# A change to a kernel

A Trainium2 kernel in raw Bass. Each change is traced through the code before it is run; then its result is given, and at the end why.

## The inputs

From the reference program:

~~~python
D_MODEL = 1024
BATCH = 1
SEQ = 256
DEPTH = 2
GRID_W = 64
CTX_LEN = 256
HEAD_DIM = 64
N_HEADS_TOTAL = D_MODEL // HEAD_DIM
A_HEADS = N_HEADS_TOTAL // 2
A_KV_HEADS = A_HEADS // 4
A_REP = A_HEADS // A_KV_HEADS
B_HEADS = N_HEADS_TOTAL // 4
C_HEADS = N_HEADS_TOTAL // 4
DIFF_DIM = HEAD_DIM // 2
WIN_H_MAX = 8
WIN_W = 16
Q_BLOCK = 128
FFN_DIM = ((8 * D_MODEL // 3 + 127) // 128) * 128
ROPE_THETA = 10000.0
EPS = 1e-6
IN_SIZES = (A_HEADS * HEAD_DIM, A_KV_HEADS * HEAD_DIM, A_KV_HEADS * HEAD_DIM,
            B_HEADS * HEAD_DIM, B_HEADS * HEAD_DIM, B_HEADS * HEAD_DIM,
            C_HEADS * HEAD_DIM, C_HEADS * HEAD_DIM, C_HEADS * HEAD_DIM)
IN_COLS = A_HEADS * HEAD_DIM + 2 * A_KV_HEADS * HEAD_DIM + 3 * B_HEADS * HEAD_DIM + 3 * C_HEADS * HEAD_DIM
N_META = 16
BLOCK = 128
N_PAD = BLOCK - N_META
FOX_HEADS = 8
FOX_HEAD_DIM = D_MODEL // 16
FOX_WIDTH = FOX_HEADS * FOX_HEAD_DIM
GLA_HEADS = 4
GLA_WIDTH = D_MODEL // 2
GLA_DK = GLA_DV // 2
def setup_inputs(seed=0):
    out = dict(first_inputs(seed))
    for name, value in second_inputs(seed + 1).items():
        if name != "x":
            out[name + "_2"] = value
    return out
def setup_inputs(seed=0):
    import zlib
    import numpy as np
    out = dict(_drawn_inputs(seed))
    spreads = {}
    factors = {'g_norm1': 8.0,
     'gq_a': 8.0,
     'gk_a': 8.0,
     'gq_b': 8.0,
     'gk_b': 8.0,
     'rpb_b': 8.0,
     'gq_c': 8.0,
     'gk_c': 8.0,
     'lambda_q1': 6.446,
     'lambda_k1': 5.477,
     'lambda_q2': 5.983,
     'lambda_k2': 3.208,
     'g_subln': 22.815,
     'g_norm2': 5.505,
     'conv_b': 5.971,
     'g_gla_out_2': 95.966,
     'g_post_ffn1_2': 24.032,
     'g_pre_ffn2_2': 22.549,
     'g_post_ffn2_2': 45.577,
     'w_alpha_up_2': 4.149,
     'b_alpha_2': 8.0,
     'b_f_2': 64.0,
     'g_pre_ffn1_2': 8.0,
     'g_pre_mix_2': 8.0,
     'g_post_mix_2': 26.657}
    for name, (base, spread) in spreads.items():
        noise = np.random.default_rng([zlib.crc32(name.encode()), seed]).standard_normal(out[name].shape)
        drawn = base * np.exp(spread * noise) if base else spread * noise
        out[name] = __import__('jax').numpy.asarray(drawn.astype(out[name].dtype))
    for name, factor in factors.items():
        out[name] = (out[name] * factor).astype(out[name].dtype)
    return out
~~~

## The kernel

This version passes the check below. Parts that the changes do not touch are left out, as marked.

~~~python
import math
from contextlib import ExitStack
import numpy as np
import concourse.bass as bass
from concourse import mybir
F32 = mybir.dt.float32
F32R = mybir.dt.float32r
I32 = mybir.dt.int32
ALU = mybir.AluOpType
ACT = mybir.ActivationFunctionType
AX = mybir.AxisListType
P = 128
D = 1024
KT = D // P
FT = 22
TX = 256
TC = 256
T1 = TX + TC
# ... lines 19 to 22 left out
RING = 4
CH = KT * P
ADA_RING = 8
AHEAD = 3
GROUP = 3
X0 = T1 - TX
X2 = X0 - NMETA
BANK = 512
NADA = 6 * KT
# ... lines 32 to 40 stand in the diff
MIX_DENSE, MIX = 41, 49
FIRST_GV, FIRST_FV, FIRST_FQK, FIRST_GR, FIRST_GATE = 5, 9, 13, 21, 25
Z_AT, DIAG_AT, EDGE_AT, LEV_AT, FOX_AT, GLA_AT, SILU_AT = 4, 6, 9, 10, 16, 18, 31
FOX_PER, FOX_END = (3, 2), (12, 20)
# ... lines 45 to 57 left out
def mix_order():
    tail = [("fox", 0), ("dense", 33), ("fox", 1), ("dense", 34), ("fox", 2), ("dense", 35), ("fox", 3), ("dense", 36),
            ("gla", 0), ("dense", 37), ("gla", 1), ("dense", 38), ("dense", 39), ("gla", 2), ("dense", 40), ("gla", 3)]
    return [("dense", i) for i in range(33)] + tail
def first_chunk(j):
    return KT * (j % 2) + j // 2
class Step:
    def __init__(self, i, k, unroll):
        self.i, self.k, self.unroll, self.j = i, k, unroll, i * unroll + k
    def over(self, base, d):
        return self.i * (self.unroll // d) + (base + self.k) // d
def steps(eng, n, unroll, peel=0, tail=0):
    turns = n // unroll
    if turns - peel < 2:
        peel = turns
    for i in range(peel):
        for k in range(unroll):
            yield Step(i, k, unroll)
    if turns > peel:
        with eng.Fori(peel, turns - tail) as i:
            for k in range(unroll):
                yield Step(i, k, unroll)
        for i in range(turns - tail, turns):
            for k in range(unroll):
                yield Step(i, k, unroll)
    for k in range(n - turns * unroll):
        yield Step(turns, k, unroll)
# ... lines 85 to 87 left out
def plan():
# ... lines 89 to 98 left out
    stages, n0, g0 = {}, 0, 0
    for name, source, n, tiles in spec:
        stages[name] = Stage(name, source, n, tiles, n0, g0)
# ... lines 102 to 111 left out
def build_program(nc, io):
    stages, n_chunks = plan()
    row, n_rows = vector_rows()
    ctx = ExitStack()
    with ctx:
        top = [0]
        def sb(name, shape, dtype=F32, at=None):
            size = 4 * int(np.prod(shape[1:]))
            size = -(-size // 32) * 32
            if at is None:
                at = top[0]
                top[0] += size
            return nc.alloc_sbuf_tensor_at(name, [P] + list(shape[1:]), dtype, offset=base + at)
        slab_bytes = 212832
        slab = ctx.enter_context(nc.sbuf_tensor("slab", [P, slab_bytes // 4], F32))
        base = nc.sbuf_base - slab_bytes if nc.sbuf_base >= slab_bytes else 0
        xT = sb("xT", [P, KT, T1])
        h_at = top[0]
        hH = sb("hH", [P, KT, T1], F32R)
        hL = sb("hL", [P, KT, T1], F32R)
        raw = sb("raw", [P, RING, CH])
        wh = sb("wh", [P, RING, CH], F32R)
        wl = sb("wl", [P, RING, CH], F32R)
# ... lines 135 to 138 left out
        mod = sb("mod", [P, NADA, 2])
# ... lines 140 to 147 left out
        arena = top[0]
        actH = sb("actH", [P, FT, T1], F32R)
        actL = sb("actL", [P, FT, T1], F32R)
# ... lines 151 to 154 left out
        top[0] = ffn_top
# ... lines 156 to 158 left out
        top[0] = arena
        nh32 = sb("nh32", [P, KT, T1])
        top[0] = ffn_top + 4 * 2 * T1
        nsq = sb("nsq", [P, 2, T1])
        nrstd = sb("nrstd", [P, 2, T1])
# ... lines 164 to 176 stand in the diff
        qkL = nc.alloc_sbuf_tensor_at("qkL", [P, 13, T1], F32R, offset=base + top[0])
        qk = sb("qk", [P, 13, T1])
        swapH = sb("swapH", [P, T1], F32R)
# ... lines 180 to 182 left out
        csum = nc.alloc_sbuf_tensor_at("csum", [P, T1], F32, offset=base + top[0])
# ... lines 184 to 188 left out
        ada_rest = nc.alloc_sbuf_tensor_at("ada_rest", [P, 2, CH], F32, offset=base + top[0])
        ada_raw = nc.alloc_sbuf_tensor_at("ada_raw", [P, ADA_RING, CH], F32, offset=base + arena + 4 * KT * T1)
        assert arena + 4 * (KT * T1 + ADA_RING * CH) <= probs_at
# ... lines 192 to 194 left out
        top[0] = probs_at
# ... lines 196 to 204 left out
        top[0] = shared_top
        c_wide = sb("c_wide", [P, 2, 512])
        c_sums = sb("c_sums", [P, 2, 2 * NADA])
        fold = sb("fold", [P, 64])
        assert top[0] <= slab_bytes, top[0]
        top[0] = arena
        actH2 = sb("actH2", [P, FT, T2], F32R)
        actL2 = sb("actL2", [P, FT, T2], F32R)
# ... lines 213 to 221 left out
        top[0] = keep
        foxHL = nc.alloc_sbuf_tensor_at("foxHL", [P, 8, T2], F32R, offset=base + keep)
        qk2 = sb("qk2", [P, 12, T2])
        glaH = nc.alloc_sbuf_tensor_at("glaH", [P, 4, T2], F32R, offset=base + top[0])
        glaL = nc.alloc_sbuf_tensor_at("glaL", [P, 4, T2], F32R, offset=base + top[0] + 16 * T2)
# ... lines 227 to 232 left out
        top[0] = arena
# ... lines 234 to 241 left out
        assert arena + merged <= top[0] - 4 * T2 and top[0] <= arena + 4 * FT * T2
# ... lines 243 to 250 left out
        edge = nc.alloc_sbuf_tensor_at("edge", [P, 4, 2, P], F32, offset=base + top[0])
# ... lines 252 to 255 left out
        top[0] = fox_at
# ... lines 257 to 262 left out
        top[0] = max(mix_top, norm2_top, shared_top)
        assert top[0] <= slab_bytes, top[0]
        ps = ctx.enter_context(nc.psum_tensor("ps", [P, 8, BANK], F32))
        def sem(name):
            return ctx.enter_context(nc.semaphore(name))
        raw_loaded = [sem(f"raw_loaded{s}") for s in range(RING)]
        ada_loaded = [sem(f"ada_loaded{s}") for s in range(ADA_RING)]
        ada_rest_loaded = [sem(f"ada_rest_loaded{s}") for s in range(2)]
        weights_loaded = [sem(f"weights_loaded{slot}") for slot in range(2)]
# ... lines 272 to 278 stand in the diff
        ada_row_ready = sem("ada_row_ready")
        ada_turned = sem("ada_turned")
        h_split = sem("h_split")
# ... lines 282 to 348 left out
        actH_ready = sem("actH_ready")
# ... lines 350 to 414 left out
        before = None
# ... lines 416 to 493 left out
        def head_tiles(l):
            tq = T1 if l == 0 else TX
# ... lines 496 to 514 left out
        S = stages
# ... lines 516 to 526 left out
        def _(sp):
            sp.dma_start(rows_in[:], io["rows"].rearrange("(g p) c -> p g c", p=P)).then_inc(rows_loaded, 16)
            for j in range(ADA_FIRST):
                if j >= ADA_RING:
                    sp.wait_ge(ada_used, j - ADA_RING + 1)
                if j == RAW_AT:
                    for c in range(EARLY):
                        sp.wait_ge(l_split, c + 1)
                        sp.dma_start(raw[:, c, :], io["w_qk"][0, KT + c]).then_inc(raw_loaded[c], 16)
                sp.dma_start(ada_raw[:, j % ADA_RING, :], io["w_ada"][0, first_chunk(j)]).then_inc(ada_loaded[j % ADA_RING], 16)
            for st in stages.values():
                w = io[st.source[0]][st.source[1]]
                first = st.source[2] if len(st.source) > 2 else 0
                down = st.name.startswith("down")
                for s in steps(sp, st.n, 12 if down else RING):
                    if st.n0 == 0 and s.j < EARLY:
                        continue
                    slot = (st.n0 + s.k) % RING
                    sp.wait_ge(l_split, st.n0 + s.j + 1)
                    if down:
                        part = s.k % 3
# ... lines 548 to 552 left out
                    sp.dma_start(raw[:, slot, 0:size], src).then_inc(raw_loaded[slot], 16)
# ... lines 554 to 559 left out
        def _(pool):
            pool.dma_start(ident[:], io["ident"]).then_inc(tables_loaded, 16)
            for half in range(2):
                ks = slice(KT // 2 * half, KT // 2 * (half + 1))
                for dst, name in ((xT[:, ks, X0:T1], "xT"), (xT[:, ks, 0:TC], "ctxT")):
                    pool.dma_start(dst, io[name].rearrange("(k p) t -> p k t", p=P)[:, ks]).then_inc(x_loaded[half], 16)
            for l in range(2):
# ... lines 567 to 571 left out
                def attention_tables():
                    pool.dma_start(band[:], io["band"]).then_inc(attn_tables, 16)
                    for qt in range(2):
                        for r in range(2):
                            first = 3 - (2 * qt + r)
                            pool.dma_start(bias_b[64 * r:64 * r + 64, qt].rearrange("p h (k c) -> p h k c", c=64),
                                           io["rpb"][l, :, :, first:first + 4, :]).then_inc(attn_tables, 16)
# ... lines 579 to 582 left out
                pool.dma_start(blocks[:], io["blocks"]).then_inc(head_tables, 16)
                pool.dma_start(rope[:], io["rope"]).then_inc(head_tables, 16)
                if l == 0:
                    for j in range(ADA_FIRST, NADA):
                        if j >= ADA_FIRST + 2:
                            pool.wait_ge(ada_used, j - 1)
                        pool.dma_start(ada_rest[:, j % 2, :], io["w_ada"][0, j]).then_inc(ada_rest_loaded[j % 2], 16)
# ... lines 590 to 601 left out
                                                  ALU.mult)
                    last.then_inc(pair_scaled, 1)
                if l == 0:
# ... lines 605 to 631 stand in the diff
                pool.wait_ge(y_ready, y_tiles[f"down1_{l}"] + 8)
                for dst, name in ((mask[:, T2 - P:T2], "causal"), (lmask[:], "lmask"), (wal[32:48], "wal%d" % l)):
                    src = io["w_alpha"][l].rearrange("r (t c) -> r t c", c=P) if name.startswith("wal") else io[name]
# ... lines 635 to 644 left out
        def _(pe):
# ... lines 646 to 649 left out
            def tile_w(slot, t):
                return wh[:, slot, t * P:(t + 1) * P], wl[:, slot, t * P:(t + 1) * P]
            def first_group(st, high, low, base, src=(hH, hL), lo=0, T=T2, ks=range(KT)):
                tiles = [((st.n0 + c) % RING, (st.g0 + c) % 4) for c in range(GROUP)]
                for c, (slot, bank) in enumerate(tiles):
                    pe.wait_ge(l_split, RING + st.n0 + c + 1)
                    pe.wait_ge(bank_free[bank], (st.g0 + c) // 4 + 1)
                for k in ks:
                    pe.wait_ge(high, base + k + 1)
                    for slot, bank in tiles:
                        w_h, w_l = tile_w(slot, k)
                        pe.matmul(ps[:, bank, lo:T], w_h, src[0][:, k, lo:T], start=k == 0, stop=False)
                        pe.matmul(ps[:, bank, lo:T], w_l, src[0][:, k, lo:T], start=False, stop=False)
                    pe.wait_ge(low, base + k + 1)
                    for slot, bank in tiles:
                        last = pe.matmul(ps[:, bank, lo:T], tile_w(slot, k)[0], src[1][:, k, lo:T], start=False, stop=k == KT - 1)
                        if k == KT - 1:
                            last.then_inc(chunk_used, 1)
            def feature_major(st, T, src=(hH, hL), peel=0, after=None, skip=0, mid=None, lo=0):
                for s in steps(pe, st.n, RING, peel=max(peel, skip > 0)):
                    if isinstance(s.j, int) and s.j < skip:
                        continue
                    slot, bank = (st.n0 + s.k) % RING, (st.g0 + s.k) % 4
                    pe.wait_ge(l_split, RING + st.n0 + s.j + 1)
                    pe.wait_ge(bank_free[bank], s.over(st.g0, 4) + 1)
                    for k in range(KT):
                        last = product(ps[:, bank, lo:T], *tile_w(slot, k), src[0][:, k, lo:T], src[1][:, k, lo:T],
                                       k == 0, k == KT - 1)
                        if mid and isinstance(s.j, int) and s.j == skip and k == 5:
# ... lines 679 to 682 left out
            def token_major(st, tiles, hook):
                for i, (j, w) in enumerate(groups(st)):
                    slot, banks = (st.n0 + j) % RING, [(st.g0 + j + i) % 4 for i in range(w)]
# ... lines 686 to 688 left out
                    for t, t0 in enumerate(tiles):
                        out = ps[:, banks[t // 2 if w == 2 else 0], (t % (4 // w)) * w * P:(t % (4 // w) + 1) * w * P]
                        for k in range(KT):
                            b_h, b_l = wh[:, slot:slot + w, k * P:(k + 1) * P], wl[:, slot:slot + w, k * P:(k + 1) * P]
# ... lines 693 to 696 left out
            def ada_chunk(bank, t, chunk, pad):
                for k in range(KT):
                    j = 32 * (k % 4)
                    last = pe.matmul(ps[j:j + 32, bank, t * P:(t + 1) * P], pad[:, k, :], chunk[:, k * P:(k + 1) * P],
                                     start=k < 4, stop=k >= 4)
                last.then_inc(ada_used, 1)
            def turn_rows(bank, g, rows):
                for t in range(4):
                    last = pe.matmul(ps[:, bank, bass.ds(g * 8 + 2 * t, 2)], rows[:, t * P:(t + 1) * P], ada_sel[:],
                                     start=True, stop=True)
                last.then_inc(ada_turned, 1)
            def widen(s):
# ... lines 709 to 711 left out
                for v in range(2):
                    for j in range(4):
                        last = pe.transpose(ps[:, 4 + 2 * v, j * P:(j + 1) * P], c_turn[:, v, j, :], ident[:])
# ... lines 715 to 721 stand in the diff
            def down(st, T, src, p0, lo=0):
                for s in steps(pe, st.n, 12):
                    slot, bank, part = (st.n0 + s.k) % RING, (st.g0 + s.k // 3) % 4, s.k % 3
                    pe.wait_ge(l_split, RING + st.n0 + s.j + 1)
                    if part == 0:
                        pe.wait_ge(bank_free[bank], s.i + (st.g0 + s.k // 3) // 4 + 1)
                    for k in range(DOWN_PARTS[part]):
                        kk = 8 * part + k
                        if s.k < 3 and (kk == 0 or kk >= FT - 2):
                            pe.wait_ge(actL_ready, p0 + (FT - 2 if kk == 0 else kk + 1))
                        last = product(ps[:, bank, lo:T], *tile_w(slot, k), src[0][:, kk, lo:T], src[1][:, kk, lo:T],
                                       kk == 0, kk == FT - 1)
# ... lines 734 to 744 left out
            def pair_attention(l):
# ... lines 746 to 785 left out
                n, tq = len(run), T1 if l == 0 else TX
# ... lines 787 to 818 left out
            for l in range(2):
                tq = T1 if l == 0 else TX
# ... lines 821 to 823 left out
                else:
                    pe.wait_ge(silu_c_ready, 1)
                    for j in range(ADA_FIRST):
                        g, slot = j // 4, j % ADA_RING
                        if j % 4 == 0 and g >= 2:
                            pe.wait_ge(ada_row_ready, g - 1)
                        pe.wait_ge(ada_loaded[slot], 16 * (j // ADA_RING + 1))
# ... lines 831 to 885 left out
                for i in range(GROUP, N_HEADT):
                    st, s, bank, (_, _, _, _, T) = head_chunk(l, i)
                    slot = (st.n0 + s.j) % RING
# ... lines 889 to 921 left out
            def mix(l):
                st, n = S[f"mix_{l}"], norms["pre_mix", l]
                def dense(ci):
                    kind, di = ORDER[ci]
                    slot = (st.n0 + ci) % RING
# ... lines 927 to 1093 left out
            for l in range(2):
                def ffn(which):
                    n = norms[f"pre_ffn{which}", l]
                    up, dn = f"up{which}_{l}", f"down{which}_{l}"
# ... lines 1098 to 1111 left out
        def _(act):
# ... lines 1113 to 1117 left out
            def split(st, s, ahead=AHEAD):
                base = st.n0 + ahead
                if isinstance(s.j, int) and base + s.j >= n_chunks:
                    return
                slot = (base + s.k) % RING
                act.wait_ge(raw_loaded[slot], s.over(base, RING) * 16 + 16)
                act.wait_ge(chunk_used, base + s.j + 1)
                act.activation(wh[:, slot, :], raw[:, slot, :], ACT.Copy).then_inc(h_split, 1)
# ... lines 1126 to 1131 left out
            def modulated(n):
                base = 8 * split_before[n.idx]
                for k in range(KT):
                    act.wait_ge(t_ready, base + k + 1)
# ... lines 1136 to 1144 left out
            def gained(n, k):
                act.activation(hH[:, k, n.lo:T2], xs(k, n.lo), ACT.Copy, scale=col(n.which, n.layer, k)).then_inc(hh_ready, 1)
# ... lines 1147 to 1164 left out
            def pair_attention(l):
                tq = T1 if l == 0 else TX
                csq = rtmp[:, 0].rearrange("p a t -> p (a t)")[:, 0:tq]
                crs = rtmp[:, 1].rearrange("p a t -> p (a t)")[:, 0:tq]
                def copy_even(st):
# ... lines 1170 to 1172 left out
                    act.activation(probsT[:, st.g % 2, 0, 0:st.nk], ps[:, 4, 0:st.nk], ACT.Copy).then_inc(even_copied, 1)
                def round_pair(st):
                    act.wait_ge(pair_pv, st.g + 1)
                    act.activation(hH[:, st.p, 0:tq], ps[:, st.bank, 0:tq], ACT.Copy).then_inc(pair_h, 1)
                def squares(st):
# ... lines 1178 to 1181 left out
                    act.activation(csq, ps[:, st.bank, 0:tq], ACT.Square).then_inc(diff_sq, 1)
# ... lines 1183 to 1185 left out
                for i in range(n + 7):
                    if 3 <= i < n + 3:
                        copy_even(run[i - 3])
                    if 7 <= i < n + 7 and run[i - 7].last and run[i - 7].diff:
                        st = run[i - 7]
                        act.wait_ge(diff_ms, 2 * l + st.idx + 1)
                        act.activation(crs, ps[:, st.bank, 0:tq], ACT.Ln, bias=eps_col[:]).then_inc(diff_ln, 1)
# ... lines 1193 to 1203 left out
                    if 8 <= i and i - 8 < n and run[i - 8].last and run[i - 8].diff:
                        st = run[i - 8]
                        act.wait_ge(diff_n, 2 * l + st.idx + 1)
                        act.activation(hH[:, st.p, 0:tq], csum[:, 0:tq], ACT.Copy).then_inc(diff_h, 1)
            def silus(st, p0, lo):
                def round_act(s, back, j):
                    act.wait_ge(act32_ready, p0 + j + 1)
                    act.activation(actH2[:, bass.ds(j, 1), lo:].rearrange("p a t -> p (a t)"), act32b[:, back % 2, lo:],
                                   ACT.Copy).then_inc(actH_ready, 1)
                for s in steps(act, st.n, RING, peel=1):
# ... lines 1214 to 1216 left out
                    pair = s.over(0, 2)
                    if s.k % 2 == 0:
                        act.wait_ge(bank_free[bank], s.over(st.g0, 4) + 2)
# ... lines 1220 to 1223 left out
            def values_to_sbuf(st, dst, tiles, after):
                for which, (j, w) in enumerate(groups(st)):
# ... lines 1226 to 1228 left out
                    for i in range(w):
                        bank, t0, tn = (st.g0 + j + i) % 4, i * 2, min(4 // w, tiles - i * 2)
                        act.activation(dst[:, t0:t0 + tn, j * P:(j + w) * P],
                                       ps[:, bank, 0:tn * w * P].rearrange("p (t c) -> p t c", c=w * P),
                                       ACT.Copy).then_inc(bank_free[bank], 1)
                    after(which)
            def mix(l):
# ... lines 1236 to 1241 left out
                def merged(j):
                    for t in (2 * j, 2 * j + 1):
                        act.wait_ge(merge_y, 8 * l + t + 1)
                        act.activation(actH2[:, t, lo:], y2[:, t, lo:], ACT.Copy).then_inc(merge_h, 1)
                for ci in range(MIX):
# ... lines 1247 to 1264 left out
                    if 0 <= i < 8:
# ... lines 1266 to 1268 left out
                        act.activation(dst[:, 1:3, j * P:(j + 1) * P],
                                       ps[:, 2 + i % 2, P:3 * P].rearrange("p (t c) -> p t c", c=P),
                                       ACT.Copy).then_inc(vt_copied, 1)
# ... lines 1272 to 1330 left out
                    if u:
                        act.wait_ge(fox_max, u.g + 1)
                        for c in range(2):
                            w = sp[0:u.m, u.i % 3, c, 0:u.nk]
                            last = act.activation(w, w, ACT.Exp, bias=hmax[0:u.m, u.i % 2, c:c + 1], scale=-1.0,
                                                  accum_out=hsum[0:u.m, u.i % 4, c:c + 1])
                        last.then_inc(fox_exp, 1)
                    p, rest = divmod(ci - FOX_AT - 3 - FOX_PER[l], FOX_PER[l])
                    if 0 <= p < 4 and rest == 0:
                        act.wait_ge(fox_pv, 12 * l + FOX_PER[l] * (p + 1))
                        act.activation(foxHL[:, p, lo:], ps[:, 6, lo:T2], ACT.Copy).then_inc(fox_h, 1)
# ... lines 1342 to 1344 left out
                    if ci == SILU_AT + 2:
                        act.wait_ge(gla_m, l + 1)
                        act.wait_ge(fox_pv, FOX_END[l])
                        act.activation(glaH[:, :, lo:], gsb[:, :, lo:], ACT.Copy).then_inc(gla_h, 1)
# ... lines 1349 to 1351 left out
            act.activation(silu_first[:, :, 0:2], silu_c[:], ACT.Copy).then_inc(silu_c_ready, 1)
            for l in range(2):
# ... lines 1354 to 1365 left out
                tq = T1 if l == 0 else TX
# ... lines 1367 to 1378 left out
                def head_high(i):
# ... lines 1380 to 1383 left out
                    act.activation(qkH[:, t, 0:T], qk[:, t, 0:T], ACT.Copy).then_inc(qk_high, 1)
# ... lines 1385 to 1392 left out
                for i in range(N_HEADT):
# ... lines 1394 to 1398 left out
                    if i == 2:
                        act.activation(qk[:, t, 0:T], ps[:, bank, 0:T], ACT.Copy).then_inc(bank_free[bank], 1)
# ... lines 1401 to 1408 left out
                    act.activation(qk[:, t, 0:T], ps[:, bank, 0:T], ACT.Copy).then_inc(bank_free[bank], 1)
                    for t in SUMS.get(i, ())[i == 3:]:
                        head_root(t)
                    for t in TURNS.get(i, ()):
# ... lines 1413 to 1425 stand in the diff
                    if s.j:
                        act.wait_ge(*after_tile(S[f"out{l}"], s.j - 1))
                        square(n, s.j - 1)
                    if l == 0 and s.j == 0:
# ... lines 1430 to 1437 stand in the diff
                modulated(n)
                st = S[f"up{l}"]
                p0 = pair0[f"up{l}"]
                def round_act(back, j):
# ... lines 1442 to 1448 stand in the diff
                    wait_tile(st, s)
                    if part == 0 and not (isinstance(pair, int) and pair < 2):
                        act.wait_ge(act32_ready, p0 + pair - 1)
                    tap, b = row["conv_w", l] + 44 + FT * part, row["conv_b", l] + FT * part
                    act.activation(conv[:, r, part, 0:tq], ps[:, bank, 0:tq], ACT.Identity,
                                   bias=cols[:, bass.ds(pair + b, 1)],
                                   scale=cols[:, bass.ds(pair + tap, 1)]).then_inc(conv_mid, 1)
                    if part == 1:
                        if not (isinstance(pair, int) and pair == 0):
# ... lines 1458 to 1465 stand in the diff
                if l == 1:
                    act.wait_ge(meta_loaded, 16)
                for s in steps(act, 24, 12, peel=2):
                    split(st, s)
                    if s.k % 3 == 2:
                        t = s.j // 3
                        act.wait_ge(*after_tile(st, t))
                        if l:
# ... lines 1474 to 1481 stand in the diff
            for l in range(2):
                def ffn(which):
                    up, dn = f"up{which}_{l}", f"down{which}_{l}"
                    lo = norms[f"pre_ffn{which}", l].lo
                    silus(S[up], pair0[up], lo)
                    act.preload_act_table_set("natural_log_exp_and_others")
                    st = S[dn]
                    for s in steps(act, st.n, 12, peel=2 * (st.n0 + st.n == n_chunks)):
                        split(st, s)
                        if s.k % 3 == 2:
                            bank = (st.g0 + s.k // 3) % 4
                            wait_tile(st, s)
                            tile = bass.ds(s.over(0, 3), 1)
                            act.activation(nsq2[:, tile, lo:].rearrange("p a t -> p (a t)"), ps[:, bank, lo:T2],
                                           ACT.Square, scale=D ** -0.5).then_inc(sq_ready, 1)
                            act.activation(y2[:, tile, lo:].rearrange("p a t -> p (a t)"), ps[:, bank, lo:T2], ACT.Copy,
# ... lines 1498 to 1502 left out
                def one(buf, first=0):
                    return lambda s: buf[:, bass.ds(s.j + first, 1), lo:].rearrange("p a t -> p (a t)")
# ... lines 1505 to 1509 left out
                for s in steps(act, st.n, RING):
# ... lines 1511 to 1514 left out
                    act.activation(one(y2)(s), ps[:, bank, lo:T2], ACT.Copy,
                                   scale=gains2[:, l, 1, bass.ds(s.j, 1)]).then_inc(bank_free[bank], 1)
# ... lines 1517 to 1525 left out
        def _(dve):
# ... lines 1527 to 1531 left out
            def split(st, s, ahead=AHEAD):
                base = st.n0 + ahead
                if isinstance(s.j, int) and base + s.j >= n_chunks:
                    return
                slot = (base + s.k) % RING
                dve.wait_ge(h_split, base + s.j + 1)
# ... lines 1538 to 1586 left out
            def last_norm(p):
                dve.wait_ge(root_ready, p.idx + 1)
                rstd = p.rstd.unsqueeze(1).to_broadcast([P, 2, TX])
# ... lines 1590 to 1609 left out
            def shifted(n, k):
                base = 8 * split_before[n.idx]
                dve.wait_ge(t_ready, base + k + 1)
                dve.wait_ge(hh_ready, base + k + 1)
# ... lines 1614 to 1618 left out
            def norm(n, before_scale=None):
                if before_scale:
                    before_scale()
                dve.wait_ge(root_ready, n.idx + 1)
                for k in range(KT + 1):
                    if k < KT:
# ... lines 1625 to 1634 stand in the diff
                    bank = (st.g0 + (s.k // 3 if per == 3 else s.k)) % 4
                    wait_tile(st, s)
                    segs = ((0, TX, 0, X0), (TX, TC, 1, 0)) if T == T1 else ((0, TX, 0, X0),)
                    for t0, tn, c, x0 in segs:
                        x = xT[:, bass.ds(t, 1), x0:x0 + tn].rearrange("p a t -> p (a t)")
                        g = mod[:, bass.ds(t + gate, 1), c:c + 1].rearrange("p a c -> p (a c)")
                        last = dve.scalar_tensor_tensor(x, ps[:, bank, t0:t0 + tn], g, x, ALU.mult, ALU.add)
                    last.then_inc(bank_free[bank], 1)
                    then(t)
                dve.drain()
                dve.sem_inc(x_ready, 8)
# ... lines 1646 to 1649 left out
            def pair_attention(l):
                tq = T1 if l == 0 else TX
                crs = rtmp[:, 1].rearrange("p a t -> p (a t)")[:, 0:tq]
                run = pair_steps(l)
                n = len(run)
                for i in range(n + 7):
                    if 9 <= i and i - 9 < n and run[i - 9].last and run[i - 9].diff:
                        st = run[i - 9]
                        dve.wait_ge(diff_h, 2 * l + st.idx + 1)
                        dve.tensor_tensor(hL[:, st.p, 0:tq], csum[:, 0:tq], hH[:, st.p, 0:tq].bitcast(F32),
# ... lines 1660 to 1672 left out
                    if 5 <= i < n + 5 and run[i - 5].last and not run[i - 5].diff:
                        st = run[i - 5]
                        dve.wait_ge(pair_h, 6 * l + st.idx - 1)
                        dve.tensor_tensor(hL[:, st.p, 0:tq], ps[:, st.bank, 0:tq], hH[:, st.p, 0:tq].bitcast(F32),
                                          ALU.subtract).then_inc(pair_l, 1)
                    if 8 <= i and i - 8 < n and run[i - 8].last and run[i - 8].diff:
                        st = run[i - 8]
                        dve.wait_ge(diff_rs, 2 * l + st.idx + 1)
                        dve.scalar_tensor_tensor(csum[:, 0:tq], csum[:, 0:tq], qgain[:, l, 6:7], crs, ALU.mult,
                                                 ALU.mult).then_inc(diff_n, 1)
            def mix(l):
# ... lines 1684 to 1706 left out
                def decays(lev):
                    b = 1 << lev
                    dve.wait_ge(xlev_ready, 8 * l + lev + 1)
                    for c0, n in spans(lev):
                        lo, up = halves(cb[:], c0, n, b)
# ... lines 1712 to 1874 left out
            def last_rest(t):
# ... lines 1876 to 1908 left out
            for l in range(2):
                def modulation(t0, t1, groups):
                    dve.wait_ge(ada_turned, ADA_GROUPS + 1 if l else groups)
                    products = ps[:, 7, 2 * t0:2 * t1].rearrange("p (t c) -> p t c", c=2)
# ... lines 1913 to 1931 left out
                def first_modulation(g):
                    dve.wait_ge(ada_turned, g + 1)
                    pair, r, gain = slice(2 * g, 2 * g + 2), row["b_ada", 0], row["g_norm1", 0] + 2 * g
# ... lines 1935 to 1985 left out
                for i in range(N_HEADT):
# ... lines 1987 to 1998 left out
                    if i == N_HEADT - 1:
                        dve.wait_ge(attn_tables, 16 * 5 * (l + 1))
                        for qt in range(2):
                            v = bias_b[:, qt]
                            last = dve.tensor_tensor(v, v, band[:].unsqueeze(1).to_broadcast([P, 4, TX]), ALU.min)
# ... lines 2004 to 2021 left out
                if l == 0:
                    modulation(ADA_FIRST, NADA, ADA_GROUPS)
                pair_attention(l)
                if l == 0:
                    for v in range(2):
                        tiles_of = silu_c[:].rearrange("p (s j) c -> p c j s", s=2)[:, v]
                        last = dve.tensor_copy(c_turn[:, v].rearrange("p j (s f) -> p j s f", s=2),
                                               tiles_of.unsqueeze(3).to_broadcast([P, 4, 2, 64]))
                    last.then_inc(c_turn_ready, 1)
                    dve.tensor_reduce(fold[:], ident[:].rearrange("p (s f) -> p f s", s=2), AX.X, ALU.add).then_inc(fold_ready, 1)
                tq = T1 if l == 0 else TX
                def in_out(t):
                    if t >= 2:
                        add_square(norms["n2", l])
# ... lines 2036 to 2042 stand in the diff
                segs = tq // TX
                def rest_act(back, j):
                    dve.wait_ge(actH_ready, p0 + j + 1)
# ... lines 2046 to 2052 stand in the diff
                    g = 2 * p0 + s.j
                    dve.wait_ge(conv_mid, g + 1)
                    w0 = row["conv_w", l] + FT * part
                    y = conv[:, r, part, 0:tq].rearrange("p (s t) -> p s t", s=segs)
                    v = ps[:, bank, 0:tq].rearrange("p (s t) -> p s t", s=segs)
                    dve.scalar_tensor_tensor(y[:, :, 1:TX], v[:, :, 0:TX - 1], cols[:, bass.ds(pair + w0, 1)],
                                             y[:, :, 1:TX], ALU.mult, ALU.add).then_inc(conv_tap, 1)
                    dve.wait_ge(conv_tap, g + 1)
# ... lines 2061 to 2076 stand in the diff
            for l in range(2):
                for i, (name, f) in enumerate((("g_post_ffn1_2", 0.5), ("g_post_mix_2", 1.0), ("g_post_ffn2_2", 0.5))):
                    r = row[name, l]
                    last = dve.tensor_scalar(gains2[:, l, i, :], cols[:, r:r + KT], f, None, ALU.mult)
            link(last)
            dve.wait_ge(root_ready, norms["pre_ffn1", 0].idx + 1)
            for l in range(2):
                def ffn(which):
                    st = S[f"up{which}_{l}"]
                    p0 = pair0[st.name]
                    rstd, lo = norms[f"pre_ffn{which}", l].rstd, norms[f"pre_ffn{which}", l].lo
                    def rest_act(back, j):
                        dve.wait_ge(actH_ready, p0 + j + 1)
                        one = (slice(None), bass.ds(j, 1), slice(lo, T2))
# ... lines 2091 to 2093 left out
                    for s in steps(dve, st.n, RING, peel=1):
                        if not presplit(st, s, st):
                            split(st, s)
                        pair = s.over(0, 2)
# ... lines 2098 to 2103 left out
                        if not (isinstance(pair, int) and pair < 2):
                            dve.wait_ge(actL_ready, p0 + pair - 1)
                        dve.tensor_tensor(act32b[:, r, lo:], ps[:, bank, lo:T2], rstd,
                                          ALU.mult).then_inc(bank_free[bank], 1)
                        if not (isinstance(pair, int) and pair == 0):
                            rest_act(s.k // 2 + 1, pair - 1)
                        dve.wait_ge(bank_free[bank], s.over(st.g0, 4) + 2)
                        dve.wait_ge(silu_ready, p0 + pair + 1)
                        dve.tensor_tensor(act32b[:, r, lo:], act32b[:, r, lo:], silu2[:, r, lo:], ALU.mult).then_inc(act32_ready, 1)
                    rest_act(FT - 1, FT - 1)
                    for s in steps(dve, 24, 12, peel=2):
                        if s.j == 23:
                            add_square(norms[f"post_ffn{which}", l])
                        split(S[f"down{which}_{l}"], s)
# ... lines 2118 to 2212 left out
    for which in (1, 2):
# ... lines 2214 to 2216 left out
def kernel(**inputs):
# ... lines 2218 to 2221 left out
    arrays, io = {}, {}
    for name, a in {**laid_out(given), **constant_tables()}.items():
        a = np.ascontiguousarray(a)
        arrays[f"in_{name}"] = a
        io[name] = nc.dram_tensor(f"in_{name}", a.shape, mybir.dt.from_np(a.dtype), kind="ExternalInput").ap()
    io["out"] = nc.dram_tensor("out_x", (D, TX), F32, kind="ExternalOutput").ap()
# ... lines 2228 to 2230 left out
~~~

## The check

Each version is built for the chip and then run in the instruction-level simulator with its race detector on. The run must end, and the outputs must be finite and agree with the reference within bounds. A version can fail by a data race, a semaphore race, a deadlock, NaN or inf, wrong values, a read of memory that it has not written, or a refusal by the build. The simulator fills memory that was never written with NaN and refuses most reads of bytes that still belong to an earlier tile.

## Change 1, to the kernel above

~~~diff
--- before.py
+++ after.py
@@ -32,9 +32,8 @@
 ADA_FIRST = 2 * KT
 EARLY = 3
 RAW_AT = 8
-SUM_OUT, SUM_UP = 3, 18
-SUM_EARLY = SUM_OUT + 3 * SUM_UP // 2 + 1
-SUM_DOWN = [j for j in range(24) if j % 3 < 2 or j == 2]
+SUM_OUT, SUM_UP = (2, 3, 5, 6), 20
+SUM_EARLY = len(SUM_OUT) + SUM_UP
 DOWN_PARTS = (8, 8, 6)
 TILES2 = ((0, 16), (16, 128), (144, 128))
 GLA_LEVELS = 7
@@ -164,13 +163,13 @@
         assert top[0] <= first_top
         top[0] = arena
         c_turn = sb("c_turn", [P, 2, 4, P])
-        top[0] = arena + 4 * T1 * SUM_UP
+        top[0] = arena + 4 * T1 * (FT - 4)
+        products_a = sb("products_a", [P, 4, 512])
+        top[0] = arena + 4 * T1 * (2 * FT - 4)
         weights_a = sb("weights_a", [P, 2, CH])
-        top[0] = arena + 4 * T1 * (FT + SUM_UP)
-        products_a = sb("products_a", [P, 2, 2, 512])
         assert top[0] == ffn_top
         weights_b = nc.alloc_sbuf_tensor_at("weights_b", [P, 2, CH], F32, offset=base + h_at)
-        products_b = nc.alloc_sbuf_tensor_at("products_b", [P, 2, 2, 512], F32, offset=base + h_at + 8 * CH)
+        products_b = nc.alloc_sbuf_tensor_at("products_b", [P, 4, 512], F32, offset=base + h_at + 8 * CH)
         top[0] = arena
         rows_in = sb("rows_in", [P, n_rows // P, P])
         top[0] = arena
@@ -272,7 +271,6 @@
         c_turn_ready = sem("c_turn_ready")
         c_turned = sem("c_turned")
         c_wide_ready = sem("c_wide_ready")
-        c_product = sem("c_product")
         c_summed = sem("c_summed")
         fold_ready = sem("fold_ready")
         ada_used = sem("ada_used")
@@ -605,27 +603,13 @@
                     pool.wait_ge(pair_pv, PAIR_STEPS[0])
                     for j in range(2):
                         pool.dma_start(weights_a[:, j, :], io["w_ada"][1, j]).then_inc(weights_loaded[j], 16)
-                    pool.wait_ge(c_wide_ready, 2)
-                    for j in range(NADA):
-                        weights, products = (weights_a, products_a) if j < SUM_EARLY else (weights_b, products_b)
-                        pool.wait_ge(weights_loaded[j % 2], 16 * (j // 2 + 1))
-                        for v in range(2):
-                            if j:
-                                pool.wait_ge(c_summed, 2 * (j - 1) + v + 1)
-                            pool.tensor_tensor(products[:, v], weights[:, j % 2, :].rearrange("p (g k) -> p g k", g=2),
-                                               c_wide[:, v].unsqueeze(1).to_broadcast([P, 2, 512]),
-                                               ALU.mult).then_inc(c_product, 1)
-                        loads = range(j + 2, j + 3)
-                        if j + 2 in (SUM_EARLY, SUM_EARLY + 1) or j + 2 >= NADA:
-                            loads = ()
-                        if j + 1 == SUM_EARLY:
-                            up, loads = stages["up0"], range(j + 1, j + 3)
+                    for j in range(2, NADA):
+                        weights = weights_a if j < SUM_EARLY else weights_b
+                        if j == SUM_EARLY:
+                            up = stages["up0"]
                             pool.wait_ge(chunk_used, RING + up.n0 + up.n)
-                        if loads:
-                            pool.wait_ge(c_product, 2 * j + 2)
-                        for i in loads:
-                            pool.dma_start(weights[:, i % 2, :] if i < SUM_EARLY else weights_b[:, i % 2, :],
-                                           io["w_ada"][1, i]).then_inc(weights_loaded[i % 2], 16)
+                        pool.wait_ge(c_summed, j - 1)
+                        pool.dma_start(weights[:, j % 2, :], io["w_ada"][1, j]).then_inc(weights_loaded[j % 2], 16)
             pool.wait_ge(h_ready, 24)
             pool.dma_start(xT[:, :, X2:X0], io["metaT"].rearrange("(k p) t -> p k t", p=P)).then_inc(meta_loaded, 16)
             for l in range(2):
@@ -715,7 +699,7 @@
                     last.then_inc(c_turned, 1)
             def fold_sums():
                 pe.wait_ge(fold_ready, 1)
-                pe.wait_ge(c_summed, 2 * NADA)
+                pe.wait_ge(c_summed, NADA)
                 for g in range(2):
                     last = pe.matmul(ps[64 * g:64 * g + 64, 7, 0:2 * NADA], fold[:], c_sums[:, g, :], start=True, stop=True)
                 last.then_inc(ada_turned, 1)
@@ -1413,13 +1397,6 @@
                         head_high(t)
                 values_to_sbuf(S[f"v{l}"], v_tok, 4, after_values)
                 pair_attention(l)
-                def sum_products(c, products):
-                    for v in range(2):
-                        act.wait_ge(c_product, 2 * c + v + 1)
-                        for g in range(2):
-                            last = act.activation(products[:, v, g, :], products[:, v, g, :], ACT.Copy,
-                                                  accum_out=c_sums[:, g, bass.ds(2 * c + v, 1)])
-                        last.then_inc(c_summed, 1)
                 n = norms["n2", l]
                 for s in steps(act, 8, RING, peel=2):
                     split(S[f"out{l}"], s)
@@ -1430,8 +1407,6 @@
                         for v in range(2):
                             act.wait_ge(c_turned, v + 1)
                             act.activation(c_wide[:, v, :], ps[:, 4 + 2 * v, :], ACT.Copy).then_inc(c_wide_ready, 1)
-                    if l == 0 and s.j in (2, 4, 6):
-                        sum_products(s.j // 2 - 1, products_a)
                 act.wait_ge(*after_tile(S[f"out{l}"], KT - 1))
                 square(n, KT - 1)
                 root(n)
@@ -1442,7 +1417,7 @@
                     act.wait_ge(act32_ready, p0 + j + 1)
                     act.activation(actH[:, bass.ds(j, 1), 0:tq].rearrange("p a t -> p (a t)"), act32[:, back % 2, 0:tq],
                                    ACT.Copy).then_inc(actH_ready, 1)
-                for s in steps(act, st.n, RING, peel=1, tail=2 * (1 - l)):
+                for s in steps(act, st.n, RING, peel=1):
                     bank, r, part = (st.g0 + s.k) % 4, (s.k // 2) % 2, s.k % 2
                     pair = s.over(0, 2)
                     split(st, s)
@@ -1458,8 +1433,6 @@
                             round_act(s.k // 2 + 1, pair - 1)
                         act.wait_ge(conv_done, p0 + pair + 1)
                         act.activation(conv[:, r, 1, 0:tq], conv[:, r, 1, 0:tq], ACT.Silu).then_inc(silu_ready, 1)
-                    if l == 0 and not (isinstance(s.j, int) and s.j >= 2 * SUM_UP) and (s.k or isinstance(s.i, int)):
-                        sum_products(s.i * 3 + (s.k + SUM_OUT), products_a)
                 round_act(FT - 1, FT - 1)
                 st = S[f"down{l}"]
                 act.preload_act_table_set("natural_log_exp_and_others")
@@ -1474,8 +1447,6 @@
                             gained(norms["pre_ffn1", 0], t)
                         else:
                             square(norms["n1", 1], t)
-                    if l == 0 and s.j in SUM_DOWN:
-                        sum_products(SUM_EARLY + SUM_DOWN.index(s.j), products_b)
             split(S["up1_0"], Step(0, 0, RING))
             split(S["up1_0"], Step(0, 1, RING))
             root(norms["pre_ffn1", 0])
@@ -1625,10 +1596,22 @@
                         scaled(n, k)
                     if k >= 1:
                         shifted(n, k - 1)
-            def add_gated(st, l, gate, T, unroll, then):
+            def sum_chunk(c, loads, slot, vectors, weights, products):
+                dve.wait_ge(weights_loaded[slot], 16 * loads)
+                if not (isinstance(c, int) and c == 0):
+                    dve.wait_ge(c_summed, c)
+                for v in vectors:
+                    for g in range(2):
+                        last = dve.scalar_tensor_tensor(products[:, 2 * v + g, :], weights[:, slot, 512 * g:512 * g + 512], 1.0,
+                                                        c_wide[:, v, :], ALU.mult, ALU.mult, accum_out=c_sums[:, g, bass.ds(2 * c + v, 1)])
+                if v == 1:
+                    last.then_inc(c_summed, 1)
+            def add_gated(st, l, gate, T, unroll, then, between=None):
                 per = unroll // 4 if unroll == 12 else 1
                 for s in steps(dve, st.n, unroll, peel=2):
                     split(st, s)
+                    if between:
+                        between(s.j)
                     if per == 3 and s.k % 3 != 2:
                         continue
                     t = s.over(0, 3) if per == 3 else s.j
@@ -2036,7 +2019,15 @@
                 def in_down(t):
                     if t >= 2:
                         add_square(norms["n1", 1])
-                add_gated(S[f"out{l}"], l, 16, tq, RING, then=in_out)
+                def sum_in_out(j):
+                    if j in SUM_OUT:
+                        c = SUM_OUT.index(j)
+                        dve.wait_ge(c_wide_ready, 2)
+                        sum_chunk(c, c // 2 + 1, c % 2, (0, 1), weights_a, products_a)
+                def sum_in_down(j):
+                    c = SUM_EARLY + j
+                    sum_chunk(c, c // 2 + 1, c % 2, (0, 1), weights_b, products_b)
+                add_gated(S[f"out{l}"], l, 16, tq, RING, then=in_out, between=None if l else sum_in_out)
                 norm(norms["n2", l])
                 st = S[f"up{l}"]
                 p0 = pair0[f"up{l}"]
@@ -2046,7 +2037,7 @@
                     one = (slice(None), bass.ds(j, 1), slice(0, tq))
                     dve.tensor_tensor(actL[one].rearrange("p a t -> p (a t)"), act32[:, back % 2, 0:tq],
                                       actH[one].rearrange("p a t -> p (a t)").bitcast(F32), ALU.subtract).then_inc(actL_ready, 1)
-                for s in steps(dve, st.n, RING, peel=1):
+                for s in steps(dve, st.n, RING, peel=1, tail=1 - l):
                     bank, r, part = (st.g0 + s.k) % 4, (s.k // 2) % 2, s.k % 2
                     pair = s.over(0, 2)
                     split(st, s)
@@ -2061,16 +2052,23 @@
                     ins = dve.scalar_tensor_tensor(y[:, :, 0:TX - 1], v[:, :, 1:TX], cols[:, bass.ds(pair + w0 + 88, 1)],
                                                    y[:, :, 0:TX - 1], ALU.mult, ALU.add)
                     ins.then_inc(bank_free[bank], 1)
+                    summing = l == 0 and not (isinstance(pair, int) and pair >= SUM_UP)
+                    chunk = s.over(2 * len(SUM_OUT), 2)
+                    loads = s.over(2 * len(SUM_OUT), 4) + 1
+                    if part == 0 and summing:
+                        sum_chunk(chunk, loads, s.k // 2, (0,), weights_a, products_a)
                     if part == 1:
                         dve.drain()
                         dve.sem_inc(conv_done, 1)
                         if not (isinstance(pair, int) and pair == 0):
                             rest_act(s.k // 2 + 1, pair - 1)
+                        if summing:
+                            sum_chunk(chunk, loads, s.k // 2, (1,), weights_a, products_a)
                         dve.wait_ge(silu_ready, p0 + pair + 1)
                         dve.tensor_tensor(act32[:, r, 0:tq], conv[:, r, 0, 0:tq], conv[:, r, 1, 0:tq],
                                           ALU.mult).then_inc(act32_ready, 1)
                 rest_act(FT - 1, FT - 1)
-                add_gated(S[f"down{l}"], l, 40, tq, 12, then=last_rest if l else in_down)
+                add_gated(S[f"down{l}"], l, 40, tq, 12, then=last_rest if l else in_down, between=None if l else sum_in_down)
             rest(norms["pre_ffn1", 0], KT - 1)
             split(S["up1_0"], Step(0, 0, RING))
             split(S["up1_0"], Step(0, 1, RING))
~~~

### Trace

1. The hunks in order.
 - Constants: SUM_OUT is now a tuple of 4 and SUM_UP is 20, so SUM_EARLY = 24. SUM_DOWN is gone.
 - Layout: products_a moves to arena + 4·T1·18 and weights_a to arena + 4·T1·40. products_b keeps its place with a new shape.
 - Semaphore c_product is removed.
 - Pool: the multiplies are gone; only the loads of w_ada[1, j] remain, behind c_summed j-1, with chunk_used at j = 24.
 - PE: fold_sums waits c_summed NADA instead of 2·NADA.
 - ACT: sum_products and its three call sites are removed, and the up loop loses its tail.
 - DVE: sum_chunk is added. add_gated gets `between`. The up loop gets tail 1-l, and calls sum_chunk at part 0 for v=0 and at part 1 for v=1.

2. Count of chunks. The out stage has c = 0..3 at j = 2,3,5,6. The up stage has pairs 0..19, c = 4..23. The down stage has j 0..23, c = 24..47. The total is 48 = NADA, and c_summed rises by one per chunk, so fold_sums' wait for 48 matches. `2 * c + v` fills columns 0..95 of c_sums, which holds 2·NADA = 96.

3. Loop forms. The out stage has n=8, unroll 4, turns 2, peel 2, so every j is an int and `j in SUM_OUT` works. The down stage has n=24, unroll 12, turns 2, also all ints. The up stage on DVE has 44 steps: turns 11, peel 1, Fori over 1..9, then turn 10 unrolled. Turn 10 holds pairs 20 and 21, both ints, where `pair >= SUM_UP` turns summing off. Turn 9 holds pairs 18 and 19 and both sum.

4. Indices in the up stage. `s.over(8, 2)` = 2i + (8+k)//2 = 4 + pair. `s.over(8, 4) + 1` = i + (8+k)//4 + 1. Pair 0 gives 3 and pair 1 gives 3, as c//2+1 does for c = 4, 5. Pair 19 (i=9, k=2) gives 9+2+1 = 12, and 23//2+1 = 12. Slot s.k//2 equals c % 2. These agree.

5. Could the loads deadlock or overwrite a live slot? Pool's load j waits c_summed j-1, so chunks 0..j-2 are done, and j-2 is the last reader of slot j%2. At j=24 Pool first waits for all up chunks on PE; DVE asks for chunk 24 only in the down stage. No up chunk on PE waits for chunk 24. The increments of weights_loaded[s] have one load in flight per semaphore, so a partial-count mix does not arise.

6. sum_chunk's own order. Chunk c waits c_summed ≥ c before rewriting products, whose last writer incremented c_summed. The v=0 half uses products rows 0 and 1, the v=1 half rows 2 and 3. Within one chunk they are disjoint. Since DVE completes in order (strict FIFO queue), the increment on the last instruction covers the four. scalar_tensor_tensor takes two SBUF inputs on the same start partition, plus an accumulator output; the operands are SBUF F32 at full 128 partitions. The sum of 512 products replaces ACT's accumulate of the same products.

7. Memory of the new places. One T1 tile is 4·512 = 2048 bytes. actH starts at arena and has 22 tiles; actL follows with tiles 22..43. products_a is 4·512·4 = 8192 bytes at tile 18, so its rows 0..3 are exactly actH[:, 18], [:, 19], [:, 20], [:, 21]. weights_a at tile 40 is actL[:, 18..21], with slot 0 = actL 18, 19 and slot 1 = actL 20, 21.

8. Is weights_a overwritten too soon? In pair 19, rest_act(18) writes actL[:, 18], which lies in slot 0. Chunk 22 read slot 0 in pair 18, earlier on DVE with c_summed between (the sum for pair 19 waits for 23). Chunk 23 uses slot 1 = actL 20, 21, which is written only by rest_act(20) in pair 21. Loads from j=24 go to weights_b. This place holds.

9. Is products_a overwritten, or does it overwrite? ACT writes actH[:, j] in round_act, called at part 1 of pair j+1. So actH[:, 18] is written at pair 19, part 1 (chunk 39):
 `round_act(s.k // 2 + 1, pair - 1)`, whose wait is `act.wait_ge(act32_ready, p0 + j + 1)` = p0 + 19.
 DVE raises act32_ready to p0+19 at the end of pair 18. After that, DVE's pair 19 part 0 runs the taps, then `sum_chunk(chunk, loads, s.k // 2, (0,), weights_a, products_a)`, which writes products rows 0 and 1 = actH 18 and 19. Both writes of actH 18 therefore come after the same increment, on two engines.

10. Does something else order ACT's round_act(18) after DVE's v=0 sum? ACT's path from step 38 to it:
 - Step 38's wait is act32_ready p0+18, older.
 - Step 39's split waits raw_loaded and `chunk_used, base + s.j + 1` = n0+43. Counting RING as the start, that is chunk 38's matmuls done. Its raw load needs l_split for chunk 38, which DVE made at step 35.
 - wait_tile for chunk 39 needs PE, which needs l_split of chunk 39 (DVE step 36) and bank_free of chunk 35 (DVE pair 17).
 - `act.wait_ge(conv_done, p0 + pair + 1)` would order it, but stands after round_act.
 None reaches DVE's step 38 sum, which follows that step's bank_free increment.

11. Does DVE wait for ACT's round_act(18) before the sum? Its step 38 waits conv_mid g+1 with g = 2·p0+38, raised by ACT's step 38, before round_act(18). Its wait for actH_ready p0+19 is in rest_act(18), at part 1, after the v=0 sum. So the order is open both ways: two writes to actH[:, 18]. If the DVE write lands last, rest_act and down0 read products in place of the activation.

12. The neighbouring tiles. actH 19 is written by round_act(19) at pair 20, behind act32_ready p0+20, which DVE raises after both sums of pair 19. actH 20 and 21 come later still. At pair 18 the v=0 sum touches tile 18, before act32_ready p0+19. Only pair 19, row 0 is exposed.

13. Out and down stages. weights_a now lands at tiles 40..43 directly after pair_pv, where the diff norm's buffers might lie; their offsets are left out. In the down stage, weights_b and products_b lie in hH, and loads follow chunk_used for all up0 chunks, so hH has been read; DVE writes products_b after weights_loaded. PE's later use of hH is fed by norms after c_summed in DVE order.

14. Weighing. Indices, counts and slots agree, and no cycle was found. The fault is the unordered pair in pair 19 of layer 0: ACT's write of actH[:, 18] against DVE's write of products_a row 0, the same 2048 bytes per partition. It is unordered on every schedule, and the race detector should report it before the values are compared. A data race is forecast.

Verdict before the run: it fails with a data race (chance of passing: 7 in 100).

### Result

The version failed with a data race.

~~~text
RaceCondition: Single-core race (core 0)
WRITE(actH_68) without proper synchronization with prior op WRITE(products_a_78) which is DVE instruction #609, but this WRITE is only synchronized with DVE instructions through #605.
Prior Instruction I-17878 : DVE TensorScalarPtr out=[dt.float32@products_a_78_set:[[2048, 128], [1, 512]], dt.float32@c_sums_105_set:R[DVE_tmp_17876][[192, 128], [1, 1]]] in=[dt.float32@weights_a_79_set+1024:[[2048, 128], [1, 512]], 1, dt.float32@c_wide_104_set:[[1024, 128], [1, 512]]] op0=AluOpType.mult reverse0=False op1=AluOpType.mult reverse1=False apply_transpose=False is_tensor_scalar_addr=False is_scalar_tensor_tensor=True is_tensor_tensor_scan=False negate_second_output=False 
Current Instruction I-13949 : ACT Activation out=[dt.float32r@actH_68_set:R[Activation_tmp_13947][[11264, 128], [1, 512]]] in=[dt.float32@act32_71_set:[[1024, 128], [1, 512]], 0, 1, 0] func=ActivationFunctionType.Copy  update:S[actH_ready]++1
~~~

## Trying a fix

Steps 9 to 12 found it: #609 is the `products_a` row 0 write of an odd-slot chunk (`weights_a` +1024), chunk 23 in pair 19. The `actH` write, `round_act(18)`, is ordered only through #605. A repair must put that write behind the v=0 sum.

~~~diff
--- before.py
+++ after.py
@@ -1430,7 +1430,7 @@
                                    scale=cols[:, bass.ds(pair + tap, 1)]).then_inc(conv_mid, 1)
                     if part == 1:
+                        act.wait_ge(conv_done, p0 + pair + 1)
                         if not (isinstance(pair, int) and pair == 0):
                             round_act(s.k // 2 + 1, pair - 1)
-                        act.wait_ge(conv_done, p0 + pair + 1)
                         act.activation(conv[:, r, 1, 0:tq], conv[:, r, 1, 0:tq], ACT.Silu).then_inc(silu_ready, 1)
                 round_act(FT - 1, FT - 1)
~~~

DVE raises `conv_done` for pair 19 after a drain that follows the v=0 sum, so `round_act(18)` then overwrites finished scratch, and `rest_act(18)` still waits for `actH_ready`. No cycle arises: `conv_done` precedes `rest_act` on DVE and needs only `conv_mid`, which ACT raises earlier. The v=1 sum touches `actH` 20 and 21 alone. Counts and space stay. The down stage's sums in `weights_b` and `products_b` have not been reached yet and are the remaining risk. Chance of passing: 85 in 100.

The patched version passed the check.

The pass confirms that `round_act(18)` now follows the v=0 sum, and the down stage's sums ran clean; nothing was run on a chip. The patch cures the fault but adds order: only pair 19 of layer 0 needs it, while `round_act` inside both layers' up loops loses its overlap with DVE's taps. "needs only `conv_mid`" is false: `h_split`, `weights_loaded` and `c_summed` are awaited too, though no cycle results. "A repair must" is too strong: keeping the sums of pair 19 off `actH` tile 18 would remove the overlap as well.

## Why change 1 failed

Scratch laid over an activation tile must be finished with before another engine fills that tile. An increment raised at the end of one pair covers no write that its engine issues in the next pair.

In the old kernel `actH` tile 18 held `weights_a`. ACT's last early `sum_products`, at step 35, waited for chunk 30's products, so Pool had read those weights before `round_act` reached tile 18 at step 39.

The rule comes from the message, and the Trainium skill's overview calls unsynced concurrent access a real hazard. Values on a chip could be wrong: a late DVE write replaces the activation that `rest_act` reads (not run).

The trace in hindsight. The forecast was right. Steps 9 to 11 decided it, and step 10 had already named the wait that stood one place too late.

Step 8 is false in "written only by rest_act(20) in pair 21". Slot 1 covers `actL` 20 and 21, and tile 21 is written by `rest_act(FT - 1, FT - 1)` after the loop; the step's conclusion stands. Step 9's "called at part 1 of pair j+1" misses tile 21 of `actH` likewise, which `round_act(FT - 1, FT - 1)` writes after the loop; it holds for tile 18.

Step 6 takes completion order from a strict FIFO queue, which is an inference; the pass shows that the simulator accepts the one increment. Step 13 leans on left-out lines for the diff norm's buffers and for later use of `hH`. The patched version keeps the same `weights_a` place, so its pass speaks for that place in the simulator only.

To carry over. When scratch is laid over tiles that a loop fills progressively, take for each tile the last trip that reads or writes the scratch on its bytes. Check that the other engine's first write to that tile is ordered after that use, by a wait or a chain of waits; an increment raised before that use does not cover it.
